# A change to a kernel

A Trainium2 kernel in raw Bass. Each change is traced through the code before it is run; then its result is given, and at the end why.

## The inputs

From the reference program:

~~~python
D_MODEL = 1024
BATCH = 1
SEQ = 1024
DEPTH = 1
CHUNK = 64
POOL_WIDTH = D_MODEL // 2
POOL_WINDOWS = (2, 4, 8, 16)
N_POOL_GROUPS = len(POOL_WINDOWS)
POOL_GROUP = POOL_WIDTH // N_POOL_GROUPS
ATTN_WIDTH = D_MODEL - POOL_WIDTH
HEAD_DIM = 64
N_HEADS = ATTN_WIDTH // HEAD_DIM
Q_BLOCK = 128
IN_WIDTH = POOL_WIDTH + 3 * ATTN_WIDTH + N_HEADS
N_EXPERTS = 32
TOP_K = 4
D_EXPERT = D_MODEL
SWIGLU_LIMIT = 7.0
SWIGLU_ALPHA = 1.702
EXPERT_BLOCK = 128
RMS_EPS = 1e-5
kernel_name = 'hybrid_pool_fox_moe_block'
_drawn_inputs = setup_inputs
def setup_inputs(seed: int = 0) -> dict:
    key = jax.random.key(seed)
    ks = jax.random.split(key, 16)
    f32 = jnp.float32
    L = DEPTH
    def nrm(k, shape, scale):
        return jax.random.normal(k, shape, f32) * scale
    return {
        'x': nrm(ks[0], (BATCH, SEQ, D_MODEL), 1.0),
        'g_mix': 1.0 + nrm(ks[1], (L, D_MODEL), 0.05),
        'w_in': nrm(ks[2], (L, D_MODEL, IN_WIDTH), D_MODEL ** -0.5),
        'b_forget': 2.0 + nrm(ks[3], (L, N_HEADS), 0.5),
        'w_pool': nrm(ks[4], (L, N_POOL_GROUPS, POOL_GROUP, POOL_GROUP), POOL_GROUP ** -0.5),
        'pool_scale': 1.0 + nrm(ks[5], (L, POOL_WIDTH), 0.1),
        'w_out': nrm(ks[6], (L, D_MODEL, D_MODEL), D_MODEL ** -0.5),
        'g_ffn': 1.0 + nrm(ks[7], (L, D_MODEL), 0.05),
        'w_router': nrm(ks[8], (L, D_MODEL, N_EXPERTS), D_MODEL ** -0.5),
        'b_router': nrm(ks[9], (L, N_EXPERTS), 0.01),
        'w_up': nrm(ks[10], (L, N_EXPERTS, D_MODEL, 2 * D_EXPERT), D_MODEL ** -0.5),
        'b_up': nrm(ks[11], (L, N_EXPERTS, 2 * D_EXPERT), 0.01),
        'w_down': nrm(ks[12], (L, N_EXPERTS, D_EXPERT, D_MODEL), D_EXPERT ** -0.5),
        'b_down': nrm(ks[13], (L, N_EXPERTS, D_MODEL), 0.01),
        'g_final': 1.0 + nrm(ks[14], (D_MODEL,), 0.05),
    }
def setup_inputs(seed=0):
    import zlib
    import numpy as np
    out = dict(_drawn_inputs(seed))
    spreads = {}
    factors = {'b_up': 8.0, 'b_down': 8.0}
    for name, (base, spread) in spreads.items():
        noise = np.random.default_rng([zlib.crc32(name.encode()), seed]).standard_normal(out[name].shape)
        drawn = base * np.exp(spread * noise) if base else spread * noise
        out[name] = __import__('jax').numpy.asarray(drawn.astype(out[name].dtype))
    for name, factor in factors.items():
        out[name] = (out[name] * factor).astype(out[name].dtype)
    return out
~~~

## The kernel

This version passes the check below. Parts that the changes do not touch are left out, as marked.

~~~python
from contextlib import ExitStack, nullcontext
import numpy as np
import concourse.bass as bass
from concourse import mybir
F32 = mybir.dt.float32
F32R = mybir.dt.float32r
BF16 = mybir.dt.bfloat16
I32 = mybir.dt.int32
U32 = mybir.dt.uint32
ALU = mybir.AluOpType
ACT = mybir.ActivationFunctionType
AX = mybir.AxisListType
P = 128
D = 1024
S = 1024
KT = D // P
# ... lines 17 to 29 left out
CW = 512
NCH = 6
# ... lines 32 to 34 left out
WIDTHS = (128, 136, 152, SLOTS)
NCLS = len(WIDTHS)
# ... lines 37 to 42 stand in the diff
    def take(self, name, shape, dt, at=None):
        size = 1
        for n in shape[1:]:
            size *= n
        size *= 2 if dt == BF16 else 4
        off = self.at if at is None else at
        if at is None:
            self.at += (size + 31) // 32 * 32
            assert self.at <= self.end, (name, self.at, self.end)
        return self.nc.alloc_sbuf_tensor_at(name, shape, dt, offset=off)
def build(nc, x, g_mix, w_in, b_forget, w_pool, pool_scale, w_out, g_ffn, w_router, b_router,
          w_up, b_up, w_down, b_down, g_final, ident_in, out):
    ctx = ExitStack()
    with ctx:
        def sem(name):
            return ctx.enter_context(nc.semaphore(name))
# ... lines 59 to 68 left out
        raw = [keep.take(f"weights{i}", [P, KT, CW], F32) for i in range(NCH)]
        raw_r = [keep.take(f"weights{i}_r", [P, KT, CW], F32R, at=raw_at + 4 * KT * CW * i) for i in range(NCH)]
# ... lines 71 to 82 left out
        psum = [ps[:, i * 512:(i + 1) * 512] for i in range(8)]
        psum2 = [ps[:, i * 1024:(i + 1) * 1024] for i in range(4)]
        s_raw = [sem(f"chunk_landed{i}") for i in range(NCH)]
        s_pd = sem("item_chunk_used")
# ... lines 87 to 90 left out
            return w[0, bass.ds(e, 1), :, c0:c0 + CW].rearrange("e (k p) n -> p (e k) n", p=P)
        def narrow_chunk(e, c):
# ... lines 93 to 98 stand in the diff
        w_out0 = w_out[0]
        pro_chunks = [cols(w_in0, PW + 2 * AW), cols(w_in0, 0), cols(w_in0, PW), cols(w_in0, PW + AW),
# ... lines 101 to 161 left out
        W_SLOT, HI_SLOT = (0, 2, 0, 2), (1, 3, 1, 3)
# ... lines 163 to 202 left out
        with nc.Block() as block:
            def w_round(act, c, q):
# ... lines 205 to 208 left out
                act.activation(quarter(raw_r[HI_SLOT[c]], q), quarter(raw[W_SLOT[c]], q), ACT.Copy).then_inc(s_va, 1)
            def w_rest(dve, c, q):
                dve.wait_ge(s_va, 4 * c + q + 1)
                dve.tensor_tensor(quarter(raw_r[W_SLOT[c]], q), quarter(raw[W_SLOT[c]], q),
                                  quarter(raw_r[HI_SLOT[c]], q).bitcast(F32), ALU.subtract).then_inc(s_vb, 1)
            def h_round(act, i):
                for b in range(2):
                    act.wait_ge(s_tr, 2 * i + b + 1)
                    act.activation(hT_r[:, 4 * b:4 * b + 4, i * P:(i + 1) * P],
                                   psum[4 + b][:].rearrange("p (k t) -> p k t", k=4), ACT.Copy).then_inc(s_hh, 1)
            def h_take_rest(dve, i):
                for b in range(2):
                    dve.wait_ge(s_hh, 2 * i + b + 1)
                    k, tok = slice(4 * b, 4 * b + 4), slice(i * P, (i + 1) * P)
                    dve.tensor_tensor(h_rest[:, k, tok], psum[4 + b][:].rearrange("p (k t) -> p k t", k=4),
                                      hT_r[:, k, tok].bitcast(F32), ALU.subtract).then_inc(s_hl, 1)
# ... lines 225 to 239 left out
            def _(sp):
# ... lines 241 to 244 left out
                for i in range(2, NT):
# ... lines 246 to 249 left out
                    if i == 3:
                        sp.dma_start(raw[W_SLOT[1]][:], pro_chunks[1]).then_inc(s_wi[1], 16)
# ... lines 252 to 259 left out
                sp.dma_start(raw[W_SLOT[2]][:], pro_chunks[2]).then_inc(s_wi[2], 16)
                sp.wait_ge(s_g, N_Q)
                sp.dma_start(raw[W_SLOT[3]][:], pro_chunks[3]).then_inc(s_wi[3], 16)
                for n in range(N_Q, GRP):
                    store(sp, n)
                    if n == N_Q + 12:
                        for slot in range(2):
                            sp.wait_ge(s_st[slot], stored_before(N_Q + slot + 4))
# ... lines 268 to 273 left out
            def _(pool):
# ... lines 275 to 293 left out
                for slot in range(4):
                    pool.wait_ge(s_st[slot], stored_before(8))
                for head in range(2):
                    load_v(pool, head, head)
            def evac(eng, n):
# ... lines 299 to 308 left out
                if n % 2 == 0:
                    eng.activation(dst, psum[n % 4][:], ACT.Copy).then_inc(s_ge[0], 1)
# ... lines 311 to 391 left out
            def _(dve):
# ... lines 393 to 440 left out
                for g in range(NG):
# ... lines 442 to 447 left out
                    src, w = u, 1
                    for lev in range(g + 1):
# ... lines 450 to 457 left out
                        src, w = dst, 2 * w
# ... lines 459 to 485 left out
            def _(pe):
# ... lines 487 to 513 left out
                def v_group(i):
# ... lines 515 to 517 left out
                    w, rest = raw_r[HI_SLOT[0]], raw_r[W_SLOT[0]]
# ... lines 519 to 565 left out
                for n in range(N_U, GRP):
# ... lines 567 to 570 left out
                    w, rest, f = raw_r[HI_SLOT[c]], raw_r[W_SLOT[c]], slice(t * P, (t + 1) * P)
# ... lines 572 to 627 left out
        def banks(n):
# ... lines 629 to 641 left out
        with nc.Block() as block:
# ... lines 643 to 660 left out
            def evac_pt(eng, j, n, parity):
                for tb, k0, blocks in banks(n):
# ... lines 663 to 667 left out
                    src = psum[5 + parity][:, 0:blocks * P].rearrange("p (k t) -> p k t", t=P)
# ... lines 669 to 673 left out
            def _(act):
# ... lines 675 to 689 left out
                with act.Fori(0, NH // 2) as j:
                    for n in range(QT):
# ... lines 692 to 698 left out
                        if n == 5:
                            act.wait_ge(s_mc, 32)
                            act.activation(yp_hi[:, bass.ds(j, 1), :], ypool[:, bass.ds(j, 1), :], ACT.Copy).then_inc(s_oh, 1)
                        if n in (9, 13):
# ... lines 703 to 705 left out
                            act.activation(raw_r[half][:, q, :], raw[4 + half][:, q, :], ACT.Copy).then_inc(s_oh, 1)
                round_y(NH // 2 - 1, INNER)
            @block.vector
            def _(dve):
                dve.sem_inc(s_E[1], 1)
                dve.sem_inc(s_yl[OUTER], 1)
                dve.sem_inc(s_yl[INNER], 1)
                dve.sem_inc(s_Oy, 1)
# ... lines 714 to 727 left out
                def rest_y(j, part):
                    dve.wait_ge(s_yh[part], j + 1)
                    dve.tensor_tensor(four_tiles(ya_lo, j, part), psum[5 + part][:].rearrange("p (a b t) -> p a b t", a=2, b=2),
                                      four_tiles(ya_hi, j, part).bitcast(F32), ALU.subtract).then_inc(s_yl[part], 1)
                for n in (0, 1, 2):
                    neg_max(0, n)
                with dve.Fori(0, NH // 2) as j:
                    for n in range(QT):
# ... lines 736 to 749 left out
                        if n == 7:
                            dve.wait_ge(s_oh, 3 * j + 1)
                            dve.tensor_tensor(yp_lo[:, bass.ds(j, 1), :], ypool[:, bass.ds(j, 1), :],
                                              yp_hi[:, bass.ds(j, 1), :].bitcast(F32), ALU.subtract).then_inc(s_ol, 1)
                        if n in (11, 15):
# ... lines 755 to 757 left out
                            dve.tensor_tensor(raw_r[4 + half][:, q, :], raw[4 + half][:, q, :],
                                              raw_r[half][:, q, :].bitcast(F32), ALU.subtract).then_inc(s_ol, 1)
# ... lines 760 to 763 left out
            def _(pe):
                pe.sem_inc(s_T, 6)
                pe.sem_inc(s_O, 4)
# ... lines 767 to 896 left out
        tb_r = m.take("bias_table", [P, 2 * D], F32R)
# ... lines 898 to 910 left out
        part = m.take("last_part", [NE, ITEMS], F32)
# ... lines 912 to 915 left out
        N_CLS, N_ROW = 6, 21
        m = phase()
# ... lines 918 to 926 stand in the diff
        sg_at = m.at
        sg = m.take("glu_sigmoid", [P, 4, SLOTS], F32)
# ... lines 929 to 932 left out
        sgr = m.take("sigmoid_rows", [P, 512], F32, at=sg_at)
# ... lines 934 to 939 left out
        wh = [m.take(f"w_rounded{i}", [P, 2 * D], F32R, at=whi_at + 8 * D * i if i < 4 else WH4_AT) for i in range(5)]
# ... lines 941 to 952 left out
        selu = m.take("expert_select_up", [P, P], F32R)
# ... lines 954 to 968 left out
        BLK = (P, SLOTS - P)
# ... lines 970 to 977 left out
        s_xe = [sem("xg_even_done"), sem("xg_odd_done")]
# ... lines 979 to 984 left out
        s_hf = sem("hidden_done")
        s_ua = sem("w_up_rounded")
# ... lines 987 to 993 stand in the diff
        s_uh = sem("hidden_r_done")
        s_ul = sem("hidden_rest_done")
# ... lines 996 to 998 left out
        s_bs = sem("expert_selects_done")
# ... lines 1000 to 1009 left out
        with nc.Block() as block:
# ... lines 1011 to 1025 left out
            def x_evac(eng, i, parity, blocks=2):
                for r in range(parity, 4, 2):
                    eng.wait_ge(s_xt, 4 * i + r + 1)
                    for b in range(blocks):
                        dst = xg[:, 2 * r:2 * r + 2, b * P:b * P + BLK[b]]
                        src = psum[4 + r][:, 2 * b * P:2 * (b + 1) * P].rearrange("p (k t) -> p k t", k=2)[:, :, 0:BLK[b]]
                        if parity == 0:
                            last = eng.activation(dst, src, ACT.Copy)
                        else:
                            last = eng.tensor_copy(dst, src)
                    last.then_inc(s_xe[parity], 1)
            @block.sync
            def _(sp):
# ... lines 1039 to 1052 left out
                for c in range(NCH):
# ... lines 1054 to 1056 left out
                    sp.dma_start(rows_of(raw[c], 2 if c < 4 else 4), narrow_chunk(e0, c)).then_inc(s_raw[c], 16)
                def next_chunks(i, narrow):
                    e = sp.value_load(tab[0:1, bass.ds(i + 1, 1)], min_val=0, max_val=NE - 1)
                    for c in range(NCH):
                        sp.wait_ge(s_pd, i * NCH + (c + 1))
                        if narrow:
                            sp.dma_start(rows_of(raw[c], 2 if c < 4 else 4), narrow_chunk(e, c)).then_inc(s_raw[c], 16)
                        else:
                            sp.dma_start(raw[c][:], item_chunk(e, c)).then_inc(s_raw[c], 16)
# ... lines 1066 to 1071 left out
                for i in range(NT):
                    if i % 4 == 0:
                        sp.wait_ge(s_pd, last * NCH + (1 + i // 4))
                    sp.dma_start(ac[i][:], acc_d[i * P:(i + 1) * P, :]).then_inc(s_fl[i // 4], 16)
                sp.wait_ge(s_pd, last * NCH + 3)
# ... lines 1077 to 1081 left out
            def _(pool):
# ... lines 1083 to 1130 left out
                pool.sem_inc(s_sd, 1)
# ... lines 1132 to 1139 left out
                with pool.Fori(0, n_items - 1) as i:
# ... lines 1141 to 1149 left out
                    pool.sem_inc(s_sd, 1)
                pool.wait_ge(s_cur, n_items + 1)
                pool.wait_ge(s_pd, last * NCH + 3)
# ... lines 1153 to 1165 left out
            def _(act):
                def root(i):
# ... lines 1168 to 1172 left out
                    act.activation(tiny[:, 4:5], tiny[:, 3:4], ACT.Sqrt, bias=epsb[:], scale=1.0 / D).then_inc(s_xs, 1)
                def h2_t(i, b):
# ... lines 1175 to 1177 left out
                    act.activation(h2t[i % 2][:, 4 * b:4 * b + 4, :], psum[4 + b][:].rearrange("p (k t) -> p k t", k=4),
                                   ACT.Copy).then_inc(s_te, 1)
                def h2_rows(i):
                    act.wait_ge(s_xi, i + 1)
                    act.activation(h2r[i % 4][:], h2r[i % 4][:], ACT.Copy, scale=rst2[:, i:i + 1]).then_inc(s_h2, 1)
# ... lines 1183 to 1199 left out
                for i in range(NT):
                    last = act.activation(gall[:, i, :], ex[:, i, :], ACT.Copy, scale=gsum[:, i, 1:2])
# ... lines 1202 to 1205 left out
                act.activation(tb_r[:, 0:D], bst[:, 0:D], ACT.Copy).then_inc(s_bh, 1)
                act.activation(tb_r[0:2 * NE, D:], bst[0:2 * NE, D:], ACT.Identity, bias=one[0:2 * NE, :]).then_inc(s_bh, 1)
                act.activation(tb_r[2 * NE:, D:], bst[2 * NE:, D:], ACT.Copy).then_inc(s_bh, 1)
                act.sem_inc(s_eva, 2)
                act.sem_inc(s_ye, 1)
# ... lines 1211 to 1213 left out
                def round_weights(i, c):
                    act.wait_ge(s_raw[c], 16 * i + 16)
                    for q in range(4):
                        act.activation(quarter(whi[c - 4], q), quarter(raw[c], q), ACT.Copy).then_inc(s_wa, 1)
                def round_hidden(i, part):
                    act.wait_ge(s_hf, 2 * i + part + 2)
                    act.activation(uh[:, 4 * part:4 * part + 4, :], hid[:, 4 * part:4 * part + 4, 0:P], ACT.Copy).then_inc(s_uh, 1)
# ... lines 1221 to 1226 left out
                def y_rest(item):
                    act.wait_ge(s_rd, 2 * item + 2)
                    for j in range(4):
                        q = slice(32 * j, 32 * j + 32)
                        last = act.activation(yr[1][0:32, 256 * j:256 * j + 256], psum[1][q, 0:256], ACT.Copy, scale=gc[q, 1:2])
                    return last
                def y_evac(i, w):
# ... lines 1234 to 1236 left out
                    for c in (4, 5):
                        act.wait_ge(s_pd, i * NCH + (c + 1))
                        for q in range(2):
                            last = act.activation(yr[0][:, (c - 4) * 512 + q * 256:(c - 4) * 512 + q * 256 + 256],
                                                  psum[2 * (c % 2)][:, q * 256:q * 256 + 256], ACT.Copy, scale=gc[:, 0:1])
                            if q == 0:
# ... lines 1243 to 1264 stand in the diff
                def select_down(i):
                    e = act.value_load(tab[0:1, bass.ds(i, 1)], min_val=0, max_val=NE - 1)
                    act.activation(selx[:], pme[:, bass.ds(e, 1)].to_broadcast([P, P]), ACT.Copy).then_inc(s_bs, 1)
                def sigmoid_rows(i, part):
                    if part == 0:
                        act.wait_ge(s_up, 5 * i + 2)
                    else:
                        act.wait_ge(s_pd, i * NCH + 4)
                    act.wait_ge(s_hf, 2 * i + part + 1)
                    act.activation(sgr[:], psum[part][:], ACT.Sigmoid, scale=ALPHA).then_inc(s_sg, 1)
                def hidden_round(i, part):
                    act.wait_ge(s_up, 5 * i + part + 4)
                    act.activation(uh[:, 4 * part:4 * part + 4, :], psum[6 + part][:].rearrange("p (k t) -> p k t", k=4),
                                   ACT.Copy).then_inc(s_uh, 1)
                def y_narrow(i):
                    act.wait_ge(s_sd, i + 1)
                    act.wait_ge(s_cur, i + 2)
                    for half in range(2):
                        act.wait_ge(s_rd, 2 * i + half + 1)
                        for q in range(2):
                            last = act.activation(yr[0][:, half * 512 + q * 256:half * 512 + q * 256 + 256],
                                                  psum[2 * half][:, q * 256:q * 256 + 256], ACT.Copy, scale=gc[:, 0:1])
                            if q == 0:
# ... lines 1288 to 1310 stand in the diff
                def item(i, w, blocks):
                    sigmoids(i, w)
# ... lines 1313 to 1315 left out
                def row_scale(source, j):
# ... lines 1317 to 1321 left out
                    act.activation(fs[:, NT + 2 + j:NT + 3 + j], fs[:, j:j + 1], ACT.Sqrt, bias=epsb[:],
                                   scale=1.0 / D).then_inc(s_fa2, 1)
                x_narrow(0)
# ... lines 1325 to 1332 stand in the diff
                    act.wait_ge(s_fl[i // 4], 64)
                    row_scale(ac[i][:], i)
# ... lines 1335 to 1342 left out
            def _(dve):
                step = [0]
                def done(ins):
                    step[0] += 1
                    ins.then_inc(s_dv, 1)
# ... lines 1348 to 1400 left out
                dve.tensor_tensor(ex[:], lg[:], top8[:, :, 0:1].to_broadcast([P, NT, NE]), ALU.subtract).then_inc(s_gl, 1)
                items = ioi[0:NE, :]
                count, over, rest = sm[:, 0:1], sm[:, 1:2], sm[:, 2:3]
# ... lines 1404 to 1427 left out
                done(dve.tensor_tensor(ina[:], ina[:], inb[:], ALU.subtract))
# ... lines 1429 to 1431 left out
                dve.scalar_tensor_tensor(out=row2[:, 1, :], in0=items, scalar=st[:, NCLS - 1:NCLS], in1=ina[:, NCLS - 1, :],
                                         op0=ALU.subtract, op1=ALU.mult)
                dve.tensor_scalar(row2[:, 0, :], tsum[:], ecol[:], None, ALU.mult)
                done(dve.tensor_tensor(part[:], tsum[:], ina[:, NCLS - 1, :], ALU.subtract))
# ... lines 1436 to 1438 left out
                done(dve.scalar_tensor_tensor(out=row2[:, 1, :], in0=row2[:, 1, :], scalar=float(SLOTS), in1=tsum[:],
                                              op0=ALU.mult, op1=ALU.subtract))
# ... lines 1441 to 1453 left out
                dve.sem_inc(s_tb, 1)
                def bias_tables():
# ... lines 1456 to 1461 left out
                    for r in (1, 3):
                        rest = slice(r * NE, (r + 1) * NE)
                        dve.tensor_tensor(tb_r[rest, 0:D], bst[rest, 0:D], tb_r[rest, 0:D].bitcast(F32), ALU.subtract)
                    rest = slice(NE, 2 * NE)
# ... lines 1466 to 1471 stand in the diff
                def position_col(i, blocks, steps=2):
                    slots = P if blocks == 1 else SLOTS
                    e = dve.value_load(tab[0:1, bass.ds(i, 1)], min_val=0, max_val=NE - 1)
                    dve.wait_ge(s_ip, i + 1)
                    dve.tensor_scalar(pcol[:].unsqueeze(2), posm[:, :, bass.ds(e, 1)], tbf[:, bass.ds(i, 1)], None,
                                      ALU.subtract).then_inc(s_pc, steps)
# ... lines 1478 to 1497 left out
                def weight_rest(i, c, quarters):
                    for q in quarters:
                        dve.wait_ge(s_wa, 8 * i + 4 * (c - 4) + q + 1)
                        dve.tensor_tensor(quarter(raw_r[c], q), quarter(raw[c], q), quarter(whi[c - 4], q).bitcast(F32),
                                          ALU.subtract).then_inc(s_wb, 1)
                def hidden_rest(i, part):
                    dve.wait_ge(s_uh, 2 * i + part + 1)
                    h = slice(4 * part, 4 * part + 4)
                    dve.tensor_tensor(ul[:, h, :], hid[:, h, 0:P], uh[:, h, :].bitcast(F32), ALU.subtract).then_inc(s_ul, 1)
                def evac(i, w, c, e):
                    dve.wait_ge(s_pd, i * NCH + (c + 1))
# ... lines 1509 to 1527 left out
                def gate_in(i):
                    e = dve.value_load(tab[0:1, bass.ds(i, 1)], min_val=0, max_val=NE - 1)
                    for b in range(2):
                        dve.wait_ge(s_rw[b], 16 * i + 16)
# ... lines 1532 to 1552 stand in the diff
                def lin_rows(i, part):
                    dve.wait_ge(s_up, 5 * i + 1 + 2 * part)
                    dve.tensor_scalar(lnr[:], psum[2 + part][:], LIMIT + 1.0, 1.0 - LIMIT, ALU.min, ALU.max).then_inc(s_evd, 2)
# ... lines 1556 to 1563 left out
                def hidden_t_rest(i, part):
                    dve.wait_ge(s_uh, 2 * i + part + 1)
                    h = slice(4 * part, 4 * part + 4)
                    dve.tensor_tensor(ul[:, h, :], psum[6 + part][:].rearrange("p (k t) -> p k t", k=4),
                                      uh[:, h, :].bitcast(F32), ALU.subtract).then_inc(s_ul, 1)
                def narrow(i, blocks):
                    position_col(i + 1, blocks, 1)
                    dve.wait_ge(s_ix, i + 1)
                    dve.tensor_copy(ixm[:], ixn[:]).then_inc(s_pc, 1)
# ... lines 1573 to 1580 stand in the diff
                    dve.wait_ge(s_gn, 2 * i + 2)
# ... lines 1582 to 1597 stand in the diff
                        piece_rest(i + 1, 0)
                        piece_rest(i + 1, 1)
# ... lines 1600 to 1611 left out
                x_rest(0)
                dve.wait_ge(s_rw[1], 16)
                dve.wait_ge(s_zy, 2)
                dve.wait_ge(s_bs, 1)
                piece_rest(0, 0)
                piece_rest(0, 1)
                def item(i, w, blocks):
# ... lines 1619 to 1622 left out
                    dve.tensor_copy(selx[:], pme[:, bass.ds(e, 1)].to_broadcast([P, P])).then_inc(s_bs, 2)
# ... lines 1624 to 1659 left out
                for half in range(2):
                    dve.wait_ge(s_pd, last * NCH + (half + 5))
# ... lines 1662 to 1667 left out
            def _(pe):
# ... lines 1669 to 1760 left out
                def group(i, w, c):
                    if c == 0:
                        pe.wait_ge(s_eva, 2 * i + 1)
                        pe.wait_ge(s_xe[0], 2 * i + 2)
                        pe.wait_ge(s_xe[1], 2 * i + 2)
# ... lines 1766 to 1769 left out
                    pe.wait_ge(s_raw[c], 16 * i + 16)
                    for t in range(4):
                        o = psum[2 * (c % 2) + t // 2][:, (t % 2) * w:(t % 2 + 1) * w]
                        for k in range(KT):
                            last = pe.matmul(o, raw[c][:, k, t * P:(t + 1) * P], xg[:, k, 0:w],
                                             start=(k == 0), stop=(k == KT - 1))
                    last.then_inc(s_pd, 1)
                def rest_product(i, part):
                    pe.wait_ge(s_hf, 2 * i + part + 2)
                    for k in range(4 * part, 4 * part + 4):
                        for j in range(4):
                            c, n = 4 + j // 2, 256 * (j % 2)
                            last = pe.matmul(psum[1][32 * j:32 * j + 32, 0:256], hid[:, k, P:], raw[c][:, k, n:n + 256],
                                             start=(k == 0), stop=False)
                    if part == 1:
                        for j in range(4):
                            last = pe.matmul(psum[1][32 * j:32 * j + 32, 0:256], selx[:, 0:32].bitcast(F32),
                                             tb_r[:, 256 * j:256 * j + 256].bitcast(F32), start=False, stop=True)
                    last.then_inc(s_rd, 1)
                def split_down(i, w, blocks, x_next):
                    for c in (4, 5):
                        pe.wait_ge(s_raw[c], 16 * i + 16)
                    pe.wait_ge(s_bs, 2 * i + 2)
                    for part in range(2):
# ... lines 1794 to 1797 left out
                        for c in (4, 5):
                            if part == 0:
                                pe.wait_ge(s_evd, 4 * i + c - 1)
                            for k in range(4 * part, 4 * part + 4):
                                if k % 2 == 0:
                                    pe.wait_ge(s_wa, 8 * i + 4 * (c - 4) + k // 2 + 1)
                                if part == 0 and x_next:
                                    x_transpose(k + 4 * (c - 4), blocks)
                                pe.matmul(psum[2 * (c % 2)][:], uh[:, k, :], whi[c - 4][:, k, :], start=(k == 0), stop=False)
# ... lines 1807 to 1813 stand in the diff
                            pe.matmul(o, selx[:], tb_r[:, (c - 4) * CW:(c - 3) * CW], start=False, stop=True).then_inc(s_pd, 1)
                def x_narrow(i):
                    for k in range(KT):
                        last = pe.transpose(psum[4 + k // 4][:, k % 4 * P:(k % 4 + 1) * P], rows[0][:, k * P:(k + 1) * P], ident[:])
                        if k % 4 == 3:
                            last.then_inc(s_xt, 2)
# ... lines 1820 to 1889 stand in the diff
                                pe.wait_ge(ready, 2 * i + part + 1)
                            for k in (2 * pair, 2 * pair + 1):
                                for half in range(2):
                                    w = wh[slot][:, k % 2 * D + half * 512:k % 2 * D + half * 512 + 512]
# ... lines 1894 to 1900 stand in the diff
                                             start=False, stop=False)
                        return last
# ... lines 1903 to 1908 left out
                    down_rest(1, 1).then_inc(s_pd, 1)
# ... lines 1910 to 1913 left out
                    pe.wait_ge(s_bs, 2 * i + 2)
                    for half in range(2):
                        last = down_rest(3, half)
                        if half == 1:
                            last.then_inc(s_pd, 1)
                        pe.matmul(psum[2 * half][:], selx[:], tb_r[:, half * 512:half * 512 + 512], start=False,
# ... lines 1920 to 1924 left out
                pe.sem_inc(s_ip, 1)
                pe.wait_ge(s_z, 3)
                index_product(0, 1)
                pe.wait_ge(s_tb, 1)
                ends = class_ends(pe)
# ... lines 1930 to 1936 stand in the diff
                    group(i, w, 0)
                    group(i, w, 1)
# ... lines 1939 to 1967 left out
~~~

## The check

Each version is built for the chip and then run in the instruction-level simulator with its race detector on. The run must end, and the outputs must be finite and agree with the reference within bounds. A version can fail by a data race, a semaphore race, a deadlock, NaN or inf, wrong values, a read of memory that it has not written, or a refusal by the build. The simulator fills memory that was never written with NaN and refuses most reads of bytes that still belong to an earlier tile. The race detector takes semaphore waits and drains, with what follows from them, as order. Queue order serves between TensorE's matmuls and transposes, except in the row-tile case below; on another engine it does not order a compute instruction's write after an earlier compute instruction's read, whatever the distance. It also counts as data races, when nothing orders them, two engines on one PSUM bank and 32-partition quadrant, reads included; two matmuls from different row tiles of one tiling mode into one bank and quadrant; and two Pool instructions in which different Q7 cores both read or both write the same 16 partitions, the cores being counted from each operand's start partition. A wait on an engine's compute instruction covers its earlier compute instructions. Most reads of SBUF or PSUM bytes last written under another tensor's name are refused, padding included.

## Change 1, to the kernel above

~~~diff
--- before.py
+++ after.py
@@ -37,6 +37,11 @@
 NFULL = 7
 NOBODY = 8192.0
 ROW = D + NE
+NATIVE = 1
+U_PIECES = KT - NATIVE
+AHEAD = 3
+PIECES = U_PIECES + 4
+SLOT = (0, 1, 2, 3, 0, 4, 1, 2, 0, 3, 4)
 class Map:
     def __init__(self, nc, at, end):
         self.nc, self.at, self.end = nc, at, end
@@ -93,6 +98,14 @@
             if c < 4:
                 return w_up[0, bass.ds(e, 1), 2 * P * c:2 * P * (c + 1), :].rearrange("e (k p) n -> p (e k) n", p=P)
             return w_down[0, bass.ds(e, 1), 4 * P * (c - 4):4 * P * (c - 3), :].rearrange("e (k p) n -> p (e k) n", p=P)
+        def piece_of(buffers, j):
+            if j < U_PIECES:
+                k = j + NATIVE
+                return k // 2, rows_of(buffers[k // 2], 2)[:, k % 2, :]
+            c = 4 + (j - U_PIECES) // 2
+            return c, rows_of(buffers[c], 2)[:, (j - U_PIECES) % 2, :]
+        def before_in_slot(j):
+            return max(q for q in range(j - PIECES, j) if SLOT[q % PIECES] == SLOT[j])
         def rows_of(buffer, k):
             return buffer[:].rearrange("p k n -> p (k n)").rearrange("p (k n) -> p k n", k=k)
         w_in0 = w_in[0]
@@ -918,9 +931,9 @@
         m.at, m.end = moe_at, late_at
         WH4_AT = yp_at + 4 * (4 * S + 3 * D)
         xs_at = m.at
-        xh = m.take("x_rounded", [P, KT - 2, P], F32R)
-        xl = m.take("x_rest", [P, KT - 2, P], F32R)
-        xw = m.take("x_whole", [P, 2, P], F32)
+        xh = m.take("x_rounded", [P, U_PIECES, P], F32R)
+        xl = m.take("x_rest", [P, U_PIECES, P], F32R)
+        xw = m.take("x_whole", [P, NATIVE, P], F32)
         xg = m.take("xg", [P, KT, SLOTS], F32, at=xs_at)
         gl_at = m.at
         gl = m.take("glu", [P, 4, SLOTS], F32)
@@ -987,7 +1000,6 @@
         s_ub = sem("w_up_rest_done")
         s_fr = sem("rounded_weights_used")
         s_up = sem("up_bank_done")
-        s_xh = sem("x_first_rounded")
         s_wa = sem("w_down_rounded")
         s_wb = sem("w_down_rest_done")
         s_rd = sem("rest_products")
@@ -1243,22 +1255,26 @@
                                 last.then_inc(s_ye, 2)
                         last.then_inc(s_eva, 1)
                 def round_piece(i, j):
-                    act.wait_ge(s_fr, 10 * i + j + 1)
-                    if j < 6:
-                        act.wait_ge(s_raw[1 + j // 2], 16 * i + 16)
-                        src = rows_of(raw[1 + j // 2], 2)[:, j % 2, :]
-                        act.activation(wh[j % 5][:], src, ACT.Copy).then_inc(s_ua, 1)
+                    c, src = piece_of(raw, j)
+                    n = before_in_slot(j)
+                    act.wait_ge(s_fr, PIECES * i + PIECES + n + 1)
+                    if n % PIECES < U_PIECES:
+                        act.wait_ge(s_ub, U_PIECES * (i + n // PIECES + 1) + n % PIECES + 1)
                     else:
-                        d = 4 + (j - 6) // 2
-                        act.wait_ge(s_raw[d], 16 * i + 16)
-                        src = rows_of(raw[d], 2)[:, j % 2, :]
-                        act.activation(wh[j % 5][:], src, ACT.Copy).then_inc(s_wa, 2)
+                        act.wait_ge(s_wb, 8 * (i + n // PIECES + 1) + 2 * (n % PIECES - U_PIECES + 1))
+                    act.wait_ge(s_raw[c], 16 * i + 16)
+                    ins = act.activation(wh[SLOT[j]][:], src, ACT.Copy)
+                    if j < U_PIECES:
+                        ins.then_inc(s_ua, 1)
+                    else:
+                        ins.then_inc(s_wa, 2)
                 def x_narrow(i):
                     act.wait_ge(s_xt, 4 * i + 2)
-                    act.activation(xw[:], psum[4][:, 0:2 * P].rearrange("p (k t) -> p k t", k=2), ACT.Copy).then_inc(s_xe[0], 1)
-                    act.activation(xh[:, 0:2, :], psum[4][:, 2 * P:].rearrange("p (k t) -> p k t", k=2), ACT.Copy).then_inc(s_xh, 1)
+                    act.activation(xw[:], psum[4][:, 0:NATIVE * P].rearrange("p (k t) -> p k t", k=NATIVE), ACT.Copy)
+                    act.activation(xh[:, 0:4 - NATIVE, :], psum[4][:, NATIVE * P:].rearrange("p (k t) -> p k t", k=4 - NATIVE),
+                                   ACT.Copy).then_inc(s_xe[0], 1)
                     act.wait_ge(s_xt, 4 * i + 4)
-                    act.activation(xh[:, 2:, :], psum[5][:].rearrange("p (k t) -> p k t", k=4), ACT.Copy).then_inc(s_xe[0], 1)
+                    act.activation(xh[:, 4 - NATIVE:, :], psum[5][:].rearrange("p (k t) -> p k t", k=4), ACT.Copy).then_inc(s_xe[0], 1)
                 def select_up(i):
                     e = act.value_load(tab[0:1, bass.ds(i, 1)], min_val=0, max_val=NE - 1)
                     act.activation(selu[:], pmu[:, bass.ds(e, 1)].to_broadcast([P, P]), ACT.Copy).then_inc(s_bs, 1)
@@ -1288,23 +1304,23 @@
                                 last.then_inc(s_ye, 2)
                         last.then_inc(s_eva, 1)
                 def narrow(i, blocks):
-                    for j in range(2, 7):
+                    for j in range(AHEAD, U_PIECES + 1):
                         round_piece(i, j)
                     act.wait_ge(s_pd, i * NCH + 2)
                     select_down(i)
                     if blocks == 1:
                         select_up(i + 1)
+                    round_piece(i, U_PIECES + 1)
                     sigmoid_rows(i, 0)
+                    round_piece(i, U_PIECES + 2)
+                    sigmoid_rows(i, 1)
                     hidden_round(i, 0)
-                    sigmoid_rows(i, 1)
-                    round_piece(i, 7)
-                    round_piece(i, 8)
+                    round_piece(i, U_PIECES + 3)
                     hidden_round(i, 1)
-                    round_piece(i, 9)
                     if blocks == 1:
                         x_narrow(i + 1)
-                        round_piece(i + 1, 0)
-                        round_piece(i + 1, 1)
+                        for j in range(AHEAD):
+                            round_piece(i + 1, j)
                     y_narrow(i)
                     if blocks == 2:
                         x_evac(act, i + 1, 0, blocks)
@@ -1325,8 +1341,8 @@
                 act.wait_ge(s_bt, 1)
                 act.activation(s7[:], one[:], ACT.Sigmoid, scale=LIMIT * ALPHA)
                 select_up(0)
-                round_piece(0, 0)
-                round_piece(0, 1)
+                for j in range(AHEAD):
+                    round_piece(0, j)
                 act.wait_ge(s_zy, 2)
                 by_width(act, ends, narrow, item)
                 for i in range(NT):
@@ -1466,6 +1482,8 @@
                     done(dve.scalar_tensor_tensor(out=tb_r[rest, D:], in0=bst[rest, D:], scalar=1.0,
                                                   in1=tb_r[rest, D:].bitcast(F32), op0=ALU.add, op1=ALU.subtract))
                     dve.sem_inc(s_bt, 1)
+                dve.sem_inc(s_ub, U_PIECES)
+                dve.sem_inc(s_wb, 8)
                 dve.sem_inc(s_cur, 1)
                 dve.sem_inc(s_hf, 1)
                 dve.memset(gn[:], 0.0).then_inc(s_gn, 1)
@@ -1532,21 +1550,19 @@
                     dve.wait_ge(s_cur, i + 1)
                     dve.tensor_copy(gn[:, 0:1], rows[0][:, bass.ds(e + D, 1)]).then_inc(s_gn, 2)
                 def x_rest(i):
-                    dve.wait_ge(s_xh, i + 1)
-                    dve.tensor_tensor(xl[:, 0:2, :], psum[4][:, 2 * P:].rearrange("p (k t) -> p k t", k=2),
-                                      xh[:, 0:2, :].bitcast(F32), ALU.subtract).then_inc(s_xe[1], 1)
+                    dve.wait_ge(s_xe[0], 2 * i + 1)
+                    dve.tensor_tensor(xl[:, 0:4 - NATIVE, :], psum[4][:, NATIVE * P:].rearrange("p (k t) -> p k t", k=4 - NATIVE),
+                                      xh[:, 0:4 - NATIVE, :].bitcast(F32), ALU.subtract).then_inc(s_xe[1], 1)
                     dve.wait_ge(s_xe[0], 2 * i + 2)
-                    dve.tensor_tensor(xl[:, 2:, :], psum[5][:].rearrange("p (k t) -> p k t", k=4),
-                                      xh[:, 2:, :].bitcast(F32), ALU.subtract).then_inc(s_xe[1], 1)
+                    dve.tensor_tensor(xl[:, 4 - NATIVE:, :], psum[5][:].rearrange("p (k t) -> p k t", k=4),
+                                      xh[:, 4 - NATIVE:, :].bitcast(F32), ALU.subtract).then_inc(s_xe[1], 1)
                 def piece_rest(i, j):
-                    c = 1 + j // 2
-                    if j < 6:
-                        dve.wait_ge(s_ua, 6 * i + j + 1)
+                    if j < U_PIECES:
+                        dve.wait_ge(s_ua, U_PIECES * i + j + 1)
                     else:
-                        dve.wait_ge(s_wa, 8 * i + 2 * (j - 5))
-                    rest = rows_of(raw_r[c], 2)[:, j % 2, :]
-                    ins = dve.tensor_tensor(rest, rows_of(raw[c], 2)[:, j % 2, :], wh[j % 5][:].bitcast(F32), ALU.subtract)
-                    if j < 6:
+                        dve.wait_ge(s_wa, 8 * i + 2 * (j - U_PIECES + 1))
+                    ins = dve.tensor_tensor(piece_of(raw_r, j)[1], piece_of(raw, j)[1], wh[SLOT[j]][:].bitcast(F32), ALU.subtract)
+                    if j < U_PIECES:
                         ins.then_inc(s_ub, 1)
                     else:
                         ins.then_inc(s_wb, 2)
@@ -1573,8 +1589,8 @@
                     piece_rest(i, 2)
                     piece_rest(i, 3)
                     index(i + 1, blocks)
-                    piece_rest(i, 4)
-                    piece_rest(i, 5)
+                    for j in range(4, U_PIECES):
+                        piece_rest(i, j)
                     dve.wait_ge(s_sd, i + 1)
                     dve.wait_ge(s_ye, 4 * i + 1)
                     dve.wait_ge(s_eva, 2 * i + 2)
@@ -1582,16 +1598,16 @@
                     dve.wait_ge(s_pc, 3 * i + 5)
                     dve.tensor_copy(ixc[:], ixm[:])
                     dve.tensor_copy(gc[:], gn[:]).then_inc(s_cur, 1)
+                    piece_rest(i, U_PIECES)
                     lin_rows(i, 0)
-                    piece_rest(i, 6)
                     hidden_rows(i, 0)
+                    piece_rest(i, U_PIECES + 1)
                     hidden_t_rest(i, 0)
                     lin_rows(i, 1)
                     hidden_rows(i, 1)
-                    piece_rest(i, 7)
+                    piece_rest(i, U_PIECES + 2)
                     hidden_t_rest(i, 1)
-                    piece_rest(i, 8)
-                    piece_rest(i, 9)
+                    piece_rest(i, U_PIECES + 3)
                     if blocks == 1:
                         gate_in(i + 1)
                         x_rest(i + 1)
@@ -1807,7 +1823,7 @@
                                 pe.matmul(psum[2 * (c % 2)][:], ul[:, k, :], whi[c - 4][:, k, :], start=False, stop=False)
                     for c, part in ((4, 0), (5, 0), (4, 1), (5, 1)):
                         o = psum[2 * (c % 2)][:]
-                        pe.wait_ge(s_wb, 8 * i + 4 * part + 2 * (c - 3))
+                        pe.wait_ge(s_wb, 8 * (i + 1) + 4 * part + 2 * (c - 3))
                         for k in range(4 * part, 4 * part + 4):
                             pe.matmul(o, uh[:, k, :], raw_r[c][:, k, :], start=False, stop=False)
                         if part == 1:
@@ -1820,70 +1836,69 @@
                 def narrow(i, blocks):
                     def n_of(bank):
                         return slice(bank * 512, bank * 512 + 512)
-                    def up(bank, x, w, stop=False):
-                        return pe.matmul(psum[bank][:], x, w, start=False, stop=stop)
+                    def up(bank, x, w, start=False, stop=False):
+                        return pe.matmul(psum[bank][:], x, w, start=start, stop=stop)
+                    def bias(bank):
+                        up(bank, selu[:], tb_r[:, n_of(bank)], start=True)
+                    def up_rounded(k, *banks):
+                        j = k - NATIVE
+                        pe.wait_ge(s_ua, U_PIECES * i + j + 1)
+                        for x in (xh, xl):
+                            for bank in banks:
+                                last = up(bank, x[:, j, :], wh[SLOT[j]][:, n_of(bank)])
+                        return last
+                    def up_rest(k, *banks):
+                        j = k - NATIVE
+                        pe.wait_ge(s_ub, U_PIECES * (i + 1) + j + 1)
+                        for bank in banks:
+                            last = up(bank, xh[:, j, :], piece_of(raw_r, j)[1][:, n_of(bank)], stop=(k == KT - 1))
+                        return last
+                    pe.wait_ge(s_bs, 2 * i + 1)
+                    pe.wait_ge(s_xe[0], 2 * i + 1)
                     pe.wait_ge(s_raw[0], 16 * i + 16)
-                    pe.wait_ge(s_xe[0], 2 * i + 1)
                     for bank in (1, 3, 0, 2):
                         if bank % 2 == 0:
                             pe.wait_ge(s_eva, 2 * i + 1 + bank // 2)
-                        for k in range(2):
-                            last = pe.matmul(psum[bank][:], xw[:, k, :], rows_of(raw[0], 2)[:, k, n_of(bank)],
-                                             start=(k == 0), stop=False)
-                    last.then_inc(s_pd, 1)
-                    pe.wait_ge(s_bs, 2 * i + 1)
-                    for bank in range(4):
-                        up(bank, selu[:], tb_r[:, n_of(bank)])
-                    pe.wait_ge(s_xh, i + 1)
+                        bias(bank)
+                        up(bank, xw[:, 0, :], rows_of(raw[0], 2)[:, 0, n_of(bank)])
                     pe.wait_ge(s_xe[1], 2 * i + 1)
+                    up_rounded(1, 0, 1, 2, 3).then_inc(s_fr, 1)
+                    up_rest(1, 0, 1, 2, 3).then_inc(s_pd, 1)
                     index_product(i + 1, blocks)
-                    for k in (2, 3):
-                        pe.wait_ge(s_ua, 6 * i + k - 1)
-                        for x in (xh, xl):
-                            for bank in range(4):
-                                last = up(bank, x[:, k - 2, :], wh[k - 2][:, n_of(bank)])
-                        last.then_inc(s_fr, 1)
-                    for k in (2, 3):
-                        pe.wait_ge(s_ub, 6 * i + k - 1)
-                        for bank in range(4):
-                            last = up(bank, xh[:, k - 2, :], rows_of(raw_r[1], 2)[:, k - 2, n_of(bank)])
-                    last.then_inc(s_pd, 1)
+                    up_rounded(2, 0, 1, 2, 3).then_inc(s_fr, 1)
+                    up_rounded(3, 0, 1, 2, 3).then_inc(s_fr, 1)
+                    up_rest(2, 0, 1, 2, 3)
+                    up_rest(3, 0, 1, 2, 3).then_inc(s_pd, 1)
                     pe.wait_ge(s_xe[0], 2 * i + 2)
                     pe.wait_ge(s_xe[1], 2 * i + 2)
-                    def up_rounded(bank):
+                    up_rounded(4, 0, 1, 2, 3).then_inc(s_fr, 1)
+                    up_rounded(5, 0, 1, 2, 3).then_inc(s_fr, 1)
+                    up_rounded(6, 2, 0)
+                    up_rounded(7, 2, 0)
+                    for bank in (2, 0):
                         for k in range(4, KT):
-                            if bank == 2:
-                                pe.wait_ge(s_ua, 6 * i + k - 1)
-                            up(bank, xh[:, k - 2, :], wh[(k - 2) % 5][:, n_of(bank)])
-                            last = up(bank, xl[:, k - 2, :], wh[(k - 2) % 5][:, n_of(bank)])
-                        return last
-                    def up_rest(bank):
-                        for k in range(4, KT):
-                            if bank == 2:
-                                pe.wait_ge(s_ub, 6 * i + k - 1)
-                            last = up(bank, xh[:, k - 2, :], rows_of(raw_r[k // 2], 2)[:, k % 2, n_of(bank)], stop=(k == KT - 1))
-                            if bank == 1 and k % 2 == 1:
-                                last.then_inc(s_pd, 1)
-                        return last
+                            last = up_rest(k, bank)
+                        last.then_inc(s_up, 1)
+                    up_rounded(6, 3, 1).then_inc(s_fr, 1)
+                    up_rounded(7, 3, 1).then_inc(s_fr, 1)
+                    for k in range(4, KT):
+                        last = up_rest(k, 3)
+                    last.then_inc(s_up, 1)
+                    for k in range(4, KT):
+                        last = up_rest(k, 1)
+                        if k % 2 == 1:
+                            last.then_inc(s_pd, 1)
                     def hidden_transposes(part):
                         pe.wait_ge(s_hf, 2 * i + part + 2)
                         for t in range(4):
                             last = pe.transpose(psum[6 + part][:, t * P:(t + 1) * P], hdr[part][:, t * P:(t + 1) * P], ident[:])
                         last.then_inc(s_up, 1)
-                    up_rounded(2)
-                    up_rounded(0)
-                    up_rest(2).then_inc(s_up, 1)
-                    up_rest(0).then_inc(s_up, 1)
-                    up_rounded(3)
-                    up_rest(3).then_inc(s_up, 1)
-                    up_rounded(1).then_inc(s_fr, 4)
                     hidden_transposes(0)
-                    up_rest(1)
                     if blocks == 1:
                         x_rows_ready(i + 1)
                         x_narrow(i + 1)
                     def down_rounded(pair):
-                        slot, part = (6 + pair) % 5, pair // 2
+                        slot, part = SLOT[U_PIECES + pair], pair // 2
                         pe.wait_ge(s_wa, 8 * i + 2 * pair + 2)
                         for u, ready in ((uh, s_uh), (ul, s_ul)):
                             if pair % 2 == 0:
@@ -1894,7 +1909,7 @@
                                     last = pe.matmul(psum[2 * half][:], u[:, k, :], w, start=(u is uh and k == 0), stop=False)
                         last.then_inc(s_fr, 1)
                     def down_rest(pair, half):
-                        pe.wait_ge(s_wb, 8 * i + 2 * pair + 2)
+                        pe.wait_ge(s_wb, 8 * (i + 1) + 2 * pair + 2)
                         rest = rows_of(raw_r[4 + pair // 2], 4)
                         for k in (2 * pair, 2 * pair + 1):
                             last = pe.matmul(psum[2 * half][:], uh[:, k, :], rest[:, k % 4, half * 512:half * 512 + 512],
@@ -1930,7 +1945,7 @@
                 n_items = ends[-1]
                 pe.wait_ge(s_rw[0], 16)
                 pe.wait_ge(s_ix, 1)
-                pe.sem_inc(s_fr, 5)
+                pe.sem_inc(s_fr, PIECES)
                 x_narrow(0)
                 pe.wait_ge(s_bt, 1)
                 def item(i, w, blocks):
~~~

### Trace

1. The hunks, in diff order.
 - Constants: `NATIVE`=1, `U_PIECES`=7, `AHEAD`=3, `PIECES`=11, `SLOT`.
 - Helpers: `piece_of`, `before_in_slot`.
 - Tiles: `xh`/`xl` go from 6 to 7 blocks, `xw` from 2 to 1; `s_xh` is dropped.
 - ACT: `round_piece` waits on `s_fr` and on `s_ub` or `s_wb`; `x_narrow` is re-split; `narrow` is reordered; the prologue rounds three pieces.
 - DVE: `s_ub` seeded with 7 and `s_wb` with 8; `x_rest`, `piece_rest` and `narrow` rewritten.
 - PE: `split_down` and `down_rest` wait on `s_wb` at `8*(i+1)`; `narrow` rebuilt on banks 0-3; `s_fr` seeded with 11.

2. Piece mapping. Up piece j is k=j+1. Piece 0 is chunk 0 row 1, pieces 1,2 are chunk 1, 3,4 chunk 2, 5,6 chunk 3. Pieces 7,8 are chunk 4 halves and 9,10 chunk 5 halves. A down piece is 2048 floats, two of the four 1024-float rows, matching `k % 2 * D` in `down_rounded`. `raw_r[0]` shares the bytes of `raw[0]`. Could the rest of piece 0 spoil the native operand? The native product reads row 0 and `piece_rest` writes row 1. They are disjoint, and each read name was the last writer of its row.

3. `before_in_slot`, by hand: j=0→-3 (piece 8), 1→-5 (6), 2→-4 (7), 3→-2 (9), 4→0, 5→-1 (10), 6→1, 7→2, 8→4, 9→3, 10→5. These are the latest earlier tenants of slots 0,1,2,3,0,4,1,2,0,3,4.

4. `s_fr`. The PE increments once per piece, in order: k=1, 2, 3, 4, 5, then 6 and 7 only on the second call (banks 3,1), then four `down_rounded`. That is 11. The wait `PIECES*i + PIECES + n + 1` for i=0, j=4 is 12: seed 11 plus piece 0. For j=10 it is 17, after piece 5 is used on banks 3,1. For i=1, j=0 it is 20, after item 0's piece 8. The counts agree.

5. Does DVE still read a slot when ACT overwrites it? For n=0 the wait is `s_ub` >= 7(i+1)+1, seed 7 plus `piece_rest(i,0)`. For n=-3, 8i+4: at i=1 this is 12 = 8+2+2, after pieces 7 and 8. For n=-5, `7*(i+n//11+1)+7` is 7i+7, piece 6 of the previous item. DVE is the only printed incrementer of both semaphores and issues both seeds before its first rest, so the seeds raise no ambiguity. PE waits match: `U_PIECES*(i+1)+j+1`, `8*(i+1)+2*pair+2`, and the wide form. Wide DVE adds one per quarter, 8 per item, so the count stays aligned. Any waiter on these semaphores in left-out lines cannot be judged.

6. X path. `psum[4]` holds k=0..3: column block 0 goes to `xw`, blocks 1..3 to `xh[:, 0:3]`; `psum[5]` fills `xh[:, 3:7]`. Is the unsignalled `xw` write ordered? The next ACT instruction increments `s_xe[0]`, and a wait on it covers earlier ones. DVE reads `psum[4]` only after that count, when ACT has left the bank; `psum[5]` waits for 2i+2. ACT's next rewrite follows `hidden_round(i,1)`, whose `s_up` 5i+5 is behind every up product of item i on PE. Two counts per item remain, as `x_evac` gives in wide items.

7. PE sums. Each bank starts with `bias(bank)`, `start=True`, then k=0 native, k=1..7 with xh and xl against rounded weights, and xh against rests; stop is at k=7's rest. Bank 2, for instance: bias, k0, k1 rounded and rest, k2,k3 rounded and rests, k4..k7 rounded, rests 4..7. Nothing is missing or doubled. The stated PSUM rule clears has_written only on the first matmul, and no second start falls in a bank before its stop. The selector is awaited by `s_bs` 2i+1 before bias, and ACT rewrites `selu` only after `s_pd` 6i+2. Banks 0,2 wait on `s_eva`. Bank 1 was last read by `hidden_rows(.,1)`, after `sigmoid_rows(.,1)`, and bank 3 by `lin_rows(.,1)`; the `s_hf`-guarded transposes of the preceding item follow all three.

8. `s_pd`: k=1 rest 1, k=3 rest 2, bank 1 k=5 gives 3, k=7 gives 4, then 5 and 6 from the down rests. Before 1, PE has waited on `s_ua` and `s_ub` of piece 0 and read native row 0, so the DMA into `raw[0]` is ordered. `s_up` is bank 2, bank 0, bank 3, transposes 0, transposes 1: 5 in all.

9. Deadlock trace, narrow(i).
 - ACT rounds 3..7. Round 7 needs piece 2 used (of the rounded pieces PE needs only 0, 1 and 2, done ahead) and its rest, which DVE makes after `position_col`. That last needs the prior index product.
 - PE issues `index_product(i+1)` after piece 0, before anything needing piece 3.
 - ACT's round 8 needs piece 4 used and its rest; DVE's path through `index(i+1)` is fed by PE's index product, already issued.
 - `sigmoid_rows(i,0)` needs banks 2,0: rounds 5,6 done, rests 4..6 on DVE with no ACT action outstanding.
 - Round 9 needs pieces 3. `sigmoid_rows(i,1)` needs `s_pd` 6i+4, now before `hidden_transposes(0)`, and `s_hf` 2i+2 from `hidden_rows(i,0)`.
 - DVE's piece 8 follows round 8; `hidden_t_rest(i,0)` waits for `hidden_round(i,0)`, whose transposes need only that `s_hf`.
 - Round 10 needs piece 5 used; `hidden_round(i,1)` needs DVE's `hidden_rows(i,1)`, which precedes DVE's wait on `s_uh` 2i+2. DVE's piece 9 follows round 9.
 - ACT's three rounds for i+1 need at most `s_fr` 11i+20, after `down_rounded(1)`, and rests 7,8. Neither needs `y_narrow(i)`. No cycle appears.

10. `sgr` has one buffer and sigmoid 1 moved ahead of `hidden_round(i,0)`. Could it overwrite values in use? The kept `s_hf` 2i+2 wait closes it.

11. Handover to wide items. `whi[0]` covers wh 0,1 and is rounded after `raw[4]`, hence after `s_pd` 5. Slot 0's last tenant is piece 8, pair 1, and `down_rest(1,1)` waits on its DVE rest. The place of `down_rounded(1)` lies in left-out lines; the pair's rounded product is expected ahead of it. `whi[1]` holds slots 2,3 and waits for `s_pd` 6, past pair 2.

12. Space. The x tiles grow from 14 to 15 blocks of 512 bytes, 512 bytes more; `SLOTS` and the phase limits are left out, so no total can be formed. `xg` gains room rather than losing it.

13. Prologue. ACT now writes `wh[2]` before `act.wait_ge(s_zy, 2)`; earlier only wh 0 and 1 were written there. Does an older tile occupy those bytes with a reader that only `s_zy` orders? The allocation and the `s_zy` incrementer are left out. The printed lines show waits on `s_bt`, `s_fr`, `s_raw` and the x steps first. `wh[4]` is still first written after `s_zy`. No fault is shown, though the doubt stays open.

14. Weighing. Counts, slots, sums and orders all agree. The riskiest new access is ACT's reuse of slot 0 for piece 8, read by PE and by DVE. It closes on `s_fr` 11i+16 and `s_ub` 7(i+1)+5. The residue is the early `wh[2]` write and unseen waiters. The forecast is a pass.

Verdict before the run: it passes the check (chance of passing: 79 in 100).

### Result

The version passed the check. It also gave the right result on a Trainium2 chip.

## Why change 1 passed

A near version failed with a data race:

~~~text
RaceCondition: Single-core race (core 0)
WRITE(w_rounded0_3015) without proper synchronization with prior op READ(w_rounded0_3015) which is DVE instruction #509, but this WRITE is only synchronized with DVE instructions through #507.
Prior Instruction I-4653 : DVE TensorTensor wait:S[w_up_rounded]>=1 out=[dt.float32r@weights0_r_55_set+2048:[[4096, 128], [1, 2048]]] in=[dt.float32@weights0_49_set+2048:[[4096, 128], [1, 2048]], dt.float32@w_rounded0_3015_set:[[2048, 128], [1, 2048]]] op=AluOpType.subtract  update:S[w_up_rest_done]++1
[cut]
~~~

From that version to this one (the hunks that bear on the fault; 3 others are left out):

~~~diff
--- before.py
+++ after.py
@@ -105,7 +105,6 @@
             c = 4 + (j - U_PIECES) // 2
             return c, rows_of(buffers[c], 2)[:, (j - U_PIECES) % 2, :]
-        def slot_free(i, j):
-            n = max(q for q in range(j - PIECES, j) if SLOT[q % PIECES] == SLOT[j])
-            return PIECES * i + n + 1 + PIECES
+        def before_in_slot(j):
+            return max(q for q in range(j - PIECES, j) if SLOT[q % PIECES] == SLOT[j])
         def rows_of(buffer, k):
             return buffer[:].rearrange("p k n -> p (k n)").rearrange("p (k n) -> p k n", k=k)
@@ -1258,5 +1257,10 @@
                 def round_piece(i, j):
                     c, src = piece_of(raw, j)
-                    act.wait_ge(s_fr, slot_free(i, j))
+                    n = before_in_slot(j)
+                    act.wait_ge(s_fr, PIECES * i + PIECES + n + 1)
+                    if n % PIECES < U_PIECES:
+                        act.wait_ge(s_ub, U_PIECES * (i + n // PIECES + 1) + n % PIECES + 1)
+                    else:
+                        act.wait_ge(s_wb, 8 * (i + n // PIECES + 1) + 2 * (n % PIECES - U_PIECES + 1))
                     act.wait_ge(s_raw[c], 16 * i + 16)
                     ins = act.activation(wh[SLOT[j]][:], src, ACT.Copy)
@@ -1479,4 +1483,6 @@
                                                   in1=tb_r[rest, D:].bitcast(F32), op0=ALU.add, op1=ALU.subtract))
                     dve.sem_inc(s_bt, 1)
+                dve.sem_inc(s_ub, U_PIECES)
+                dve.sem_inc(s_wb, 8)
                 dve.sem_inc(s_cur, 1)
                 dve.sem_inc(s_hf, 1)
~~~

The easiest break was reuse of a `wh` slot, which has two readers: PE's rounded products and DVE's `piece_rest`. `act.wait_ge(s_fr, PIECES * i + PIECES + n + 1)` orders PE's reads, but for piece 4 of item 0 it does not reach DVE's rest of piece 0. In `narrow`, PE runs `up_rounded(1, 0, 1, 2, 3).then_inc(s_fr, 1)` before `up_rest` waits on `s_ub`, so that count says nothing of DVE's rest of piece 0. The added waits on `s_ub` and `s_wb` cover DVE: for item 0, piece 4 into slot 0, `s_ub` >= 8, seed 7 plus rest 0.

The near version had only `slot_free(i, j)`, an `s_fr` count. Its message names the unordered read: DVE #509, waiting for `w_up_rounded` >= 1, reading `w_rounded0` and incrementing `w_up_rest_done`, which is `piece_rest(0, 0)`. The write was synchronized only through #507; it is likely `round_piece(0, 4)`, since the message does not print that instruction.

The kernel before the change also waited only on `s_fr`. There `index_product(i + 1, blocks)` stood before the first `s_fr` increment. It likely waits on `position_col`, which follows DVE's first two rests; its body is left out.

The deciding rule, that a slot's write needs order after every reader, comes from the message and the stated check.

The trace in hindsight. The forecast was right. Step 5 decided it: `s_ub` >= 7(i+1)+1 for n=0 and `s_wb` >= 8i+4 for n=-3 recount correctly, and step 4's 12, 17 and 20 do too. Step 14 named slot reuse with the right pair, 11i+16 and 7(i+1)+5. Step 11 rested on a guess, that `down_rounded(1)` comes ahead of `down_rest(1, 1)`. Step 13 left the early `wh[2]` write open because its old tenant and `s_zy` are left out, and step 12 left the space total open. The pass settles both for the build and the race detector. The chip run was right as well, though one right run does not prove order.

To carry over. When a change moves a "used" increment earlier or reassigns slots of a rounded-weight buffer, list every engine that reads the slot and check that the next write is ordered after each one's read, by its own wait or by what follows from it, not only after PE's.
